# A change to a kernel

A Trainium2 kernel in raw Bass. Each change is traced through the code before it is run; then its result is given, and at the end why.

## The inputs

From the reference program:

~~~python
D_MODEL = 1024
BATCH = 1
SEQ = 512
DEPTH = 2
D_MIX = D_MODEL
NSA_HEADS = 6
NSA_KV_HEADS = 2
NSA_HPG = NSA_HEADS // NSA_KV_HEADS
NSA_DH = 64
NSA_CMP_LEN = 32
NSA_CMP_STRIDE = 16
NSA_SLC_LEN = 64
NSA_TOPN = 16
NSA_WINDOW = 512
NSA_Q_BLOCK = 64
NSA_FORCE = 1.0e4
MLA_HEADS = 6
MLA_Q_LORA = 256
MLA_KV_LORA = 128
MLA_NOPE = 64
MLA_ROPE = 32
MLA_VDIM = 64
MLA_Q_BLOCK = 128
ROPE_THETA = 10000.0
POOL_WINDOWS = (2, 4, 8, 16)
POOL_GROUP = 64
POOL_WIDTH = 4 * POOL_GROUP
D_FF = 4 * D_MODEL
EPS = 1e-6
NSA_Q_W = NSA_HEADS * NSA_DH
NSA_KV_W = 3 * 2 * NSA_KV_HEADS * NSA_DH
NSA_GATE_W = 3 * NSA_HEADS
IN_SPLITS = (NSA_Q_W, NSA_KV_W, NSA_GATE_W, MLA_Q_LORA, MLA_KV_LORA, MLA_ROPE, POOL_WIDTH)
P_IN = 384 + 768 + 18 + 256 + 128 + 32 + 256
kernel_name = 'hybrid_nsa_mla_pool_trunk'
_drawn_inputs = setup_inputs
def setup_inputs(seed: int = 0) -> dict:
    key = jax.random.key(seed)
    ks = jax.random.split(key, 20)
    f32 = jnp.float32
    def nrm(k, shape, s):
        return jax.random.normal(k, shape, f32) * s
    x = jax.random.normal(ks[0], (BATCH, SEQ, D_MODEL), f32)
    positions = (jnp.arange(SEQ, dtype=jnp.int32)[None, :]
                 + jax.random.randint(ks[1], (BATCH, 1), 0, 1024, dtype=jnp.int32))
    return {
        'x': x,
        'positions': positions,
        'ln1_g': 1.0 + nrm(ks[2], (DEPTH, D_MODEL), 0.05),
        'w_in': nrm(ks[3], (DEPTH, D_MODEL, P_IN), D_MODEL ** -0.5),
        'nsa_cmp_pos': nrm(ks[4], (DEPTH, 2, NSA_CMP_LEN, NSA_DH), 0.1),
        'nsa_cmp_w1': nrm(ks[5], (DEPTH, 2, NSA_CMP_LEN, NSA_DH, NSA_DH), (NSA_CMP_LEN * NSA_DH) ** -0.5),
        'nsa_cmp_w2': nrm(ks[6], (DEPTH, 2, NSA_DH, NSA_DH), NSA_DH ** -0.5),
        'mla_q_norm': 1.0 + nrm(ks[7], (DEPTH, MLA_Q_LORA), 0.05),
        'mla_w_qup': nrm(ks[8], (DEPTH, MLA_Q_LORA, MLA_HEADS * (MLA_NOPE + MLA_ROPE)), MLA_Q_LORA ** -0.5),
        'mla_kv_norm': 1.0 + nrm(ks[9], (DEPTH, MLA_KV_LORA), 0.05),
        'mla_w_kvup': nrm(ks[10], (DEPTH, MLA_KV_LORA, MLA_HEADS * (MLA_NOPE + MLA_VDIM)), MLA_KV_LORA ** -0.5),
        'pool_w': nrm(ks[11], (DEPTH, len(POOL_WINDOWS), POOL_GROUP, POOL_GROUP), POOL_GROUP ** -0.5),
        'pool_scale': 1.0 + nrm(ks[12], (DEPTH, POOL_WIDTH), 0.1),
        'w_out': nrm(ks[13], (DEPTH, D_MIX, D_MODEL), D_MIX ** -0.5),
        'ln2_g': 1.0 + nrm(ks[14], (DEPTH, D_MODEL), 0.05),
        'w_ff1': nrm(ks[15], (DEPTH, D_MODEL, D_FF), D_MODEL ** -0.5),
        'w_ff2': nrm(ks[16], (DEPTH, D_FF, D_MODEL), D_FF ** -0.5),
        'final_g': 1.0 + nrm(ks[17], (D_MODEL,), 0.05),
    }
def setup_inputs(seed=0):
    import zlib
    import numpy as np
    out = dict(_drawn_inputs(seed))
    spreads = {}
    factors = {'mla_q_norm': 8.0, 'mla_kv_norm': 5.174}
    for name, (base, spread) in spreads.items():
        noise = np.random.default_rng([zlib.crc32(name.encode()), seed]).standard_normal(out[name].shape)
        drawn = base * np.exp(spread * noise) if base else spread * noise
        out[name] = __import__('jax').numpy.asarray(drawn.astype(out[name].dtype))
    for name, factor in factors.items():
        out[name] = (out[name] * factor).astype(out[name].dtype)
    return out
~~~

## The kernel

This version passes the check below. Parts that the changes do not touch are left out, as marked.

~~~python
from contextlib import ExitStack
import numpy as np
import concourse.bass as bass
from concourse import mybir
ALU = mybir.AluOpType
ACT = mybir.ActivationFunctionType
AX_X = mybir.AxisListType.X
F32 = mybir.dt.float32
F32R = mybir.dt.float32r
BF16 = mybir.dt.bfloat16
I32 = mybir.dt.int32
P = 128
T = 512
TT = T // P
D = 1024
KT = D // P
DEPTH = 2
# ... lines 18 to 21 left out
NSA_H, NSA_G, NSA_HPG, DH = 6, 2, 3, 64
CMP_LEN, CMP_STRIDE, NB = 32, 16, 32
GATE_W = 3 * NSA_H
MLA_H, NOPE, ROPE, VD = 6, 64, 32, 64
QK = NOPE + ROPE
# ... lines 27 to 31 left out
IN_UNITS = [
# ... lines 33 to 38 left out
    [(C_Q + 256, 128)],
# ... lines 40 to 45 stand in the diff
JOBS = [("cq0", 0), ("cq1", 1), ("ncol", 7), ("post", 6), ("ckv", 2), ("nbc", 6), ("kr", 3),
# ... lines 47 to 52 left out
N_UNITS_ATT = 2 * NSA_H + MLA_H
# ... lines 54 to 66 left out
        JOBS += [(f"o{PAIR_OF[_s - 2]}", 6 + PAIR_OF[_s - 2] % 2)]
# ... lines 68 to 74 stand in the diff
G_LN2, G_NEXT, G_QN, G_KVN, G_PS = 0, KT, 2 * KT, 2 * KT + 2, 2 * KT + 3
# ... lines 76 to 81 stand in the diff
PW = 1280
# ... lines 83 to 97 left out
    def bank(self, name):
        return self.place[name][0]
    def before(self, name, l=0, c=0):
# ... lines 101 to 105 left out
PS = Psum()
class Chain:
    def __init__(self, eng, sem, per_layer, base=0):
        self.eng, self.sem, self.per, self.base, self.n, self.l = eng, sem, per_layer, base, 0, 0
    def layer(self, l):
        self.n, self.l = 0, l
    def link(self, ins):
        ins.then_inc(self.sem, 1)
        self.n += 1
        self.eng.wait_ge(self.sem, self.l * self.per + self.base + self.n)
def build(nc, x, positions, ln1_g, w_in, nsa_cmp_pos, nsa_cmp_w1, nsa_cmp_w2, mla_q_norm, mla_w_qup,
          mla_kv_norm, mla_w_kvup, pool_w, pool_scale, w_out, ln2_g, w_ff1, w_ff2, final_g,
          consts, tri, out):
    with ExitStack() as ctx:
# ... lines 120 to 124 left out
        def sb(name, shape, dt=F32):
            t = at_(name, shape, dt, top[0])
            t_off[name] = top[0]
            top[0] += -(-size(shape, dt) // 32) * 32
            return t
        t_off = {}
        def sem(name):
            return ctx.enter_context(nc.semaphore(name))
        xT = sb("xT", [P, KT, T])
        XH, XL = sb("XH", [P, KT, T], F32R), sb("XL", [P, KT, T], F32R)
        BH, BL = sb("BH", [P, KT, T], F32R), sb("BL", [P, KT, T], F32R)
        raw = sb("raw", [P, 2, KT, 256])
        WH, WL = sb("WH", [P, 2, KT, 256], F32R), sb("WL", [P, 2, KT, 256], F32R)
        io = sb("io", [P, TT, D])
        PT = sb("PT", [P, 2, PW])
        rs = sb("rs", [P, T])
        sqt = sb("sqt", [P, 3, T])
        costab, sintab = sb("costab", [P, T]), sb("sintab", [P, T])
# ... lines 143 to 149 stand in the diff
        kcv = sb("kcv", [P, 2, T + CMP_STRIDE])
        up = sb("up", [P, 2, T + CMP_STRIDE])
# ... lines 152 to 155 left out
        params, gl = sb("params", [P, PAR0 + DEPTH * PAR_L]), sb("gl", [P, PAR_L])
# ... lines 157 to 159 left out
        nmax, nms = sb("nmax", [P, 2, TT]), sb("nms", [P, 2, TT])
        ssum, fac = sb("ssum", [P, 2, TT]), sb("fac", [P, 2, TT])
        cmx, csm = sb("cmx", [P, 4 * NSA_H]), sb("csm", [P, 4 * NSA_H])
        assert top[0] <= nc.sbuf_usable_end, (top[0], nc.sbuf_usable_end)
        def over(name, shape, dt, host, skip=0):
            return at_(name, shape, dt, t_off[host] + skip)
        QM = over("QM", [P, MLA_H, T], F32, "XH")
        KM = over("KM", [P, MLA_H, T], F32, "XL")
# ... lines 168 to 173 stand in the diff
        pr = over("pr", [P, 2, PW], F32, "io")
# ... lines 175 to 180 left out
        krz, krt = over("krz", [P, T], F32, "PTc"), over("krt", [P, T], F32, "PTc", 2048)
# ... lines 182 to 190 stand in the diff
        def f32(ap):
            return ap.bitcast(F32)
        def rot(h):
            if h % 2:
                return up[64:96, 0, CMP_STRIDE:], up[64:96, 1, CMP_STRIDE:]
            return kcv[64:96, 0, 0:T], kcv[64:96, 1, 0:T]
        full = [sem(f"bank_full{b}") for b in range(8)]
        moved = [sem(f"bank_moved{b}") for b in range(8)]
# ... lines 199 to 204 stand in the diff
        zeros_set, pads_set, masks_set = sem("zeros_set"), sem("pads_set"), sem("masks_set")
        gl_ready = sem("gl_ready")
        xh_ready, xl_ready = sem("xh_ready"), sem("xl_ready")
# ... lines 208 to 214 stand in the diff
        gelu_arg, gelu_exp, hg_ready = sem("gelu_arg"), sem("gelu_exp"), sem("hg_ready")
        pool_add, pooled_ready = sem("pool_add"), sem("pooled_ready")
        qrot_ready, qm_ready = sem("qrot_ready"), sem("qm_ready")
        csub_ready, cexp_ready, cp_ready = sem("csub_ready"), sem("cexp_ready"), sem("cp_ready")
        max_ready, fac_ready, p_ready = sem("max_ready"), sem("fac_ready"), sem("p_ready")
# ... lines 220 to 225 left out
        def plain_waits(eng, *waits):
            values = [(s, eng.to_reg(v)) for s, v in waits]
            eng.wait_ge(const_loaded, 48)
            for s, v in values:
                eng.wait_ge(s, v)
        def free_before(name, l):
            return moved[PS.bank(name)], PS.before(name, l)
        def wait_full(eng, name, l=0, c=0):
            eng.wait_ge(full[PS.bank(name)], PS.before(name, l, c) + 1)
        def wait_moved(eng, name, l=0, c=0):
            eng.wait_ge(moved[PS.bank(name)], PS.before(name, l, c) + 1)
        def release(ins, name):
            ins.then_inc(moved[PS.bank(name)], 1)
# ... lines 239 to 256 stand in the diff
            par(0, ln1_g[0])
            for l in range(DEPTH):
# ... lines 259 to 261 left out
                par(b + G_QN, mla_q_norm[l])
# ... lines 263 to 270 stand in the diff
                                 src.rearrange("(k p) n -> p k n", p=P)).then_inc(raw_loaded[n % 2], 16)
                    col += width
            def load_in(n, l):
# ... lines 274 to 281 stand in the diff
                        src = w_ff2[l, bass.ds(c * D, D), 256 * (u - 4):256 * (u - 3)]
# ... lines 283 to 320 left out
        def _(pe):
            def begin(name, l=0, c=0):
                pe.wait_ge(moved[PS.bank(name)], PS.before(name, l, c))
                return psum[:, PS.bank(name), :]
            def done(mm, name):
                mm.then_inc(full[PS.bank(name)], 1)
            def three(o, wh, wl, h, lo, first, last):
                pe.matmul(o, wh, h, start=first, stop=False)
# ... lines 329 to 346 stand in the diff
                    mm = pe.matmul(o[:, t:t + 1], rs[:, t * P:(t + 1) * P], ones, start=True, stop=True)
# ... lines 348 to 351 left out
            pe.wait_ge(const_loaded, 48)
# ... lines 353 to 360 stand in the diff
                done(mm, f"p{m}")
            def attention(l):
# ... lines 363 to 378 stand in the diff
                        for t in range(TT):
                            wait_moved(pe, f"vm{t}", l)
                    for i, b, col, _ in S_TILES:
# ... lines 382 to 388 stand in the diff
                def transposes(u):
                    pe.wait_ge(p_ready, l * 4 * N_UNITS_ATT + 4 * (u + 1))
# ... lines 391 to 426 left out
                for s in range(N_UNITS_ATT + 2):
                    if s < N_UNITS_ATT:
                        scores(s)
                    if s == 0:
                        pe.wait_ge(cp_ready, l + 1)
                        pe.wait_ge(kr_spread, l + 1)
                        for b, n in ((0, 4), (1, 2)):
                            plain_waits(pe, free_before(f"ct{b}", l))
                            o = psum[:, PS.bank(f"ct{b}"), :]
                            for t in range(TT):
# ... lines 437 to 442 stand in the diff
                        values(s - 2)
# ... lines 444 to 446 left out
            def mixed(k, l):
                pe.wait_ge(bh_ready, l * B_PL + B_ORDER.index(k) + 1)
                wait_moved(pe, f"o{k}" if k < 6 else f"py{k - 6}", l)
            def gained(k, l):
# ... lines 451 to 457 stand in the diff
                for m in range(KT):
                    if m % 2 == 0:
                        unit_split(U_FF + 4 + m // 2, l, c)
# ... lines 461 to 468 stand in the diff
                plain_waits(pe, (small_loaded, (l + 1) * (16 * NSMALL)), free_before("post", l))
# ... lines 470 to 557 left out
                for t in range(TT):
# ... lines 559 to 576 stand in the diff
            pe.wait_ge(identr_ready, 1)
            pe.wait_ge(xl_ready, (2 * DEPTH + 1) * KT)
# ... lines 579 to 588 left out
        def _(act):
            def copy(o, i, **kw):
                return act.activation(o, i, ACT.Copy, **kw)
            def split_hi(n, l, job, c=None):
# ... lines 593 to 600 left out
                if n == 1:
# ... lines 602 to 622 stand in the diff
                    act.activation(BH[:, m, :], relu[:, m % 2, :], ACT.Square).then_inc(bh_ready, 1)
                    if m % 2:
                        split_hi(U_FF + m // 2 + 2, l, (f"f{m}", l, c), c)
                for m in range(KT):
                    if last:
                        wait_moved(act, f"g{m}", l, c)
                        prep(m, l * 2 + 2, gl[:, G_NEXT + m:G_NEXT + m + 1])
# ... lines 630 to 635 stand in the diff
                wait_full(act, "nbc", l)
                release(copy(rs[:], psum[:, PS.bank("nbc"), :]), "nbc")
                split_hi(3, l, ("kr", l))
                for k, (src, name) in enumerate(((cq[:, 0, :], "cq0"), (cq[:, 1, :], "cq1"), (ckv[:], "ckv"))):
# ... lines 640 to 651 stand in the diff
                    release(copy(gz[:, t, :], psum[:, PS.bank(f"v{t}"), 256:256 + GATE_W], scale=rcol[:, t:t + 1]),
# ... lines 653 to 655 left out
                act.activation(gates[:], gz[:], ACT.Exp, scale=-1.0).then_inc(gexp_ready, 1)
                split_hi(7, l, ("q1", l))
# ... lines 658 to 663 stand in the diff
# ... lines 664 to 675 left out
                for p in range(3):
                    wait_full(act, f"kn{p}", l)
# ... lines 678 to 683 stand in the diff
                    if 1 <= s <= N_UNITS_ATT:
                        u = s - 1
                        wait_full(act, f"t{u}a", l)
                        release(copy(PT[:, u % 2, 0:512], psum[:, 3, :]), f"t{u}a")
# ... lines 688 to 696 stand in the diff
# ... lines 697 to 721 left out
        def _(pool):
            chain = Chain(pool, pool_step, POOL_PL)
            def copy(o, i, r=slice(0, P)):
                one = ct[r, K_ONE:K_ONE + 1]
                for _ in i.shape[2:]:
# ... lines 727 to 743 stand in the diff
                if m == 0:
                    copy(rs[:], sqt[:, 0, :]).then_inc(sq_added, 1)
# ... lines 746 to 762 left out
            with pool.Fori(0, DEPTH) as l:
# ... lines 764 to 767 left out
                copy(kr[:, :, 32:48], kr[:, :, 16:32]).then_inc(kr_cols, 1)
# ... lines 769 to 775 stand in the diff
                for g in range(2):
                    copy(wq[:, g, :, QK:QK + 16], wq[:, g, :, QK - 16:QK])
                    copy(wq[:, g, :, QK + 16:P], wq[:, g, :, NOPE:NOPE + 16]).then_inc(wq_cols, 1)
# ... lines 779 to 785 stand in the diff
                E = T + CMP_STRIDE
                for k in range(2):
# ... lines 788 to 790 left out
                    if k:
                        chain.link(last)
                        chain.link(pool.tensor_tensor(pa[:, k, 8:E], pb[:, k, 8:E], pb[:, k, 4:E - 4], ALU.add))
                        last = pool.tensor_tensor(pb[64:P, k, 16:E], pa[64:P, k, 16:E], pa[64:P, k, 8:E - 8], ALU.add)
# ... lines 795 to 801 stand in the diff
                for h in range(MLA_H):
                    pool.wait_ge(qrot_ready, l * MLA_H + h + 1)
                    a, b = rot(h)
# ... lines 805 to 812 stand in the diff
# ... lines 813 to 822 left out
        def _(dve):
            chain = Chain(dve, dve_step, DVE_PL, DVE_PRE)
            def bank(name):
                return psum[:, PS.bank(name), :]
            def low(m, gain, need):
                dve.wait_ge(xh_ready, need)
                dve.scalar_tensor_tensor(out=XL[:, m, :], in0=xT[:, m, :], scalar=gain, in1=f32(XH[:, m, :]),
                                         op0=ALU.mult, op1=ALU.subtract).then_inc(xl_ready, 1)
# ... lines 831 to 842 left out
            def residual_norm(name, norm, spread, l=0):
# ... lines 844 to 848 left out
                if spread:
# ... lines 850 to 863 stand in the diff
# ... lines 864 to 870 left out
            for r, quarter in ((r0, 0.0), (r1, 0.25)):
# ... lines 872 to 877 left out
# ... lines 878 to 888 stand in the diff
# ... lines 889 to 894 left out
                for m in range(KT):
                    wait_full(dve, f"g{m}", l, c)
                    release(dve.tensor_tensor(xT[:, m, :], bank(f"g{m}"), xT[:, m, :], ALU.add), f"g{m}")
                    if last:
# ... lines 899 to 904 stand in the diff
# ... lines 905 to 908 left out
# ... lines 909 to 914 stand in the diff
# ... lines 915 to 927 left out
                dve.wait_ge(dve_step, l * DVE_PL + (DVE_PRE + chain.n))
                for t in range(2 * TT):
# ... lines 930 to 937 stand in the diff
# ... lines 938 to 955 left out
# ... lines 956 to 963 stand in the diff
                release(dve.tensor_copy(hx[:, 1, :], bank("hv")[0:DH, 0:2 * NB]), "hv")
                wait_moved(dve, "hk", l)
                wait_moved(dve, "hv", l)
# ... lines 967 to 979 stand in the diff
# ... lines 980 to 982 left out
                    dve.tensor_tensor(b, QM[96:128, h, :], sintab[96:128, :], ALU.mult).then_inc(qrot_ready, 1)
# ... lines 984 to 1008 left out
                for b in range(2):
                    wait_full(dve, f"cs{b}", l)
                    for t in range(TT):
                        w = 3 * NB
# ... lines 1013 to 1019 stand in the diff
# ... lines 1020 to 1039 left out
                    release(dve.tensor_copy(VM[:, t, :], bank(f"vm{t}")[:, 0:MLA_H * VD]), f"vm{t}")
# ... lines 1041 to 1055 stand in the diff
                    if 1 <= s <= N_UNITS_ATT:
                        u = s - 1
# ... lines 1058 to 1072 stand in the diff
                        dve.wait_ge(bh_ready, l * B_PL + 3 + pair)
# ... lines 1074 to 1102 left out
        for half in range(2):
# ... lines 1104 to 1107 left out
    half = ROPE // 2
# ... lines 1109 to 1128 left out
~~~

## The check

Each version is built for the chip and then run in the instruction-level simulator with its race detector on. The run must end, and the outputs must be finite and agree with the reference within bounds. A version can fail by a data race, a semaphore race, a deadlock, NaN or inf, wrong values, a read of memory that it has not written, or a refusal by the build. The simulator fills memory that was never written with NaN and refuses most reads of bytes that still belong to an earlier tile.

## Change 1, to the kernel above

~~~diff
--- before.py
+++ after.py
@@ -40,6 +40,7 @@
     [(C_POOL, 256)],
 ]
 IN_WIDTH = [256, 256, 256, 256, 256, 256, 128, 256]
+X_PIECES = 4
 U_OUT = len(IN_UNITS)
 U_FF = U_OUT + 4
 UNITS = U_FF + 8 * CHUNKS
@@ -68,7 +69,7 @@
 JOBS += [(f"x{m}", m % 4) for m in range(KT)]
 JOBS += [("ncol2", 7), ("nbc2", 6)]
 FF_JOBS = [(f"f{m}", m % 4) for m in range(KT)] + [(f"g{m}", m % 4) for m in range(KT)]
-PRE_JOBS = [("par", 7)] + [(f"p{m}", m % 4) for m in range(KT)]
+PRE_JOBS = [("par", 7)] + [(f"p{m}", m % 7) for m in range(KT)]
 POST_JOBS = [("ncol3", 7)] + [(f"y{n}", n) for n in range(2 * TT)]
 PAR0 = KT
 PAR_L = 2 * KT + 5
@@ -76,6 +77,7 @@
 K_ID, K_CM, K_RC, K_INVW, K_INVF, K_SIGN, K_ONE = 0, 128, 256, 288, 290, 291, 292
 K_W = 293
 S_TILES = [(3, 0, 0, 0), (2, 1, 0, 512), (0, 1, 384, 896), (1, 2, 0, 1024)]
+S_PSUM = {i: c for i, _, c, _ in S_TILES}
 S_COL = {i: c for i, _, _, c in S_TILES}
 T_TILES = [(0, 0, 0, 0), (1, 1, 0, 512), (3, 1, 384, 896), (2, 2, 0, 1024)]
 T_COL = {j: c for j, _, _, c in T_TILES}
@@ -143,7 +145,7 @@
         ct = sb("ct", [P, K_W])
         identb, trib = sb("identb", [P, P], BF16), sb("trib", [P, P], BF16)
         qT = sb("qT", [P, 3, T])
-        KN = sb("KN", [P, 2, 2, T])
+        KSH = sb("KSH", [P, 2, 2, T], F32R)
         VN = sb("VN", [P, TT, 256])
         gz, gates = sb("gz", [P, TT, GATE_W]), sb("gates", [P, TT, GATE_W])
         cq, ckv = sb("cq", [P, 2, T]), sb("ckv", [P, T])
@@ -168,6 +170,10 @@
         wq = over("wq", [P, 2, MLA_H, P], F32, "BH")
         wkv = over("wkv", [P, 2, MLA_H, 64], F32, "BH", 6144)
         w2 = over("w2", [DH, 3, DH], F32, "BH", 9216)
+        KSL = [over(f"KSL{b}", [P, 2, T], F32R, t, 6 * T * 4) for b, t in enumerate(("XH", "XL"))]
+        QS = [over(f"QS{h}", [P, T], F32R, "BL", h * T * 4) for h in range(4)] +\
+             [over(f"QS{h}", [P, T], F32R, "BH", (h - 2) * T * 4) for h in range(4, NSA_H)]
+        kraw = over("kraw", [P, 2, T], F32, "io", 10240)
         bcmp = over("bcmp", [P, 2, 16, 2 * NB], F32, "BL")
         sc = over("sc", [P, TT, NSA_H, NB], F32, "BL", 8192)
         hx, hg = (over(n, [DH, 2, 2 * NB], F32, "BL", 11264 + 512 * k) for k, n in enumerate(["hx", "hg"]))
@@ -182,9 +188,9 @@
         relu, asq = (over(n, [P, 2, T], F32, "io", k * 4096) for k, n in enumerate(["relu", "asq"]))
         prow = over("prow", [P, P], F32, "sqt")
         trif = over("trif", [P, P], F32, "sqt", 512)
-        posi = over("posi", [P, T], I32, "KN")
-        trig = over("trig", [P, 3, T], F32, "KN", 2048)
-        identr = over("identr", [P, P], F32R, "KN")
+        posi = over("posi", [P, T], I32, "KSH")
+        trig = over("trig", [P, 3, T], F32, "KSH", 2048)
+        identr = over("identr", [P, P], F32R, "KSH")
         ident = ct[:, K_ID:K_ID + P]
         ones = ct[:, K_ONE:K_ONE + 1]
         psum = ctx.enter_context(nc.psum_tensor("psum", [P, 8, 512], F32))
@@ -199,6 +205,7 @@
         x_loaded, par_loaded, const_loaded = sem("x_loaded"), sem("par_loaded"), sem("const_loaded")
         small_loaded, gate_loaded = sem("small_loaded"), sem("gate_loaded")
         raw_loaded = [sem(f"raw_loaded{s}") for s in range(2)]
+        w_lo0 = sem("w_lo0")
         w_hi, w_lo = sem("w_hi"), sem("w_lo")
         kr_cols = sem("kr_cols")
         wq_cols = sem("wq_cols")
@@ -208,7 +215,8 @@
         sq_ready, sq_added = sem("sq_ready"), sem("sq_added")
         rcol_ready, diag_ready, rb_ready = sem("rcol_ready"), sem("diag_ready"), sem("rb_ready")
         msq_ready, mdiag_ready = sem("msq_ready"), sem("mdiag_ready")
-        swap_ready = sem("swap_ready")
+        kh_ready, kl_ready = sem("kh_ready"), sem("kl_ready")
+        qh_ready, ql_ready = sem("qh_ready"), sem("ql_ready")
         gexp_ready, gates_ready = sem("gexp_ready"), sem("gates_ready")
         krot_ready, kr_spread = sem("krot_ready"), sem("kr_spread")
         bcmp_ready = sem("bcmp_ready")
@@ -239,18 +247,24 @@
         B_PL = KT + KT * CHUNKS
         B_ORDER = [6, 7, 0, 1, 2, 3, 4, 5]
         NSMALL = 15
-        DVE_PRE, DVE_PL = 19, 93
+        DVE_PRE, DVE_PL = 19, 99
         POOL_PRE, POOL_PL = 0, 5
+        def split_counts(n, l, c=0):
+            hi, lo = (1, 1) if n < 0 else (n + 3, n + 2)
+            return (w_hi, l * HI_PL + c * 8 + hi), (w_lo, l * UNITS + c * 8 + lo)
+        HI_PL = UNITS + 1
         def raw_count(n):
             return sum(len(IN_UNITS[k]) if k < U_OUT else 1 for k in range(n % 2, n + 1, 2))
         RAW_PL = [raw_count(UNITS - 2), raw_count(UNITS - 1)]
         block = ctx.enter_context(nc.Block())
         @block.sync
         def _(sp):
-            sp.dma_start(io[:], x[0].rearrange("(t p) d -> p t d", p=P)).then_inc(x_loaded, 16)
             sp.dma_start(ct[:], consts).then_inc(const_loaded, 16)
+            sp.dma_start(posi[:], positions.to_broadcast([P, T])).then_inc(const_loaded, 16)
             sp.dma_start(trif[:], tri).then_inc(const_loaded, 16)
-            sp.dma_start(posi[:], positions.to_broadcast([P, T])).then_inc(const_loaded, 16)
+            for k in range(X_PIECES):
+                cols = slice(k * D // X_PIECES, (k + 1) * D // X_PIECES)
+                sp.dma_start(io[:, :, cols], x[0, :, cols].rearrange("(t p) d -> p t d", p=P)).then_inc(x_loaded, 16)
             def par(row, src):
                 r = src.rearrange("(r p) -> r p", p=P)
                 sp.dma_start(prow[row:row + r.shape[0], :], r).then_inc(par_loaded, 16)
@@ -263,8 +277,7 @@
                 par(b + G_KVN, mla_kv_norm[l])
                 par(b + G_PS, pool_scale[l])
             def load(n, l, pieces):
-                need = max(n - 1, 0)
-                plain_waits(sp, (w_hi, l * UNITS + need), (w_lo, l * UNITS + need))
+                plain_waits(sp, *split_counts(n - 2, l), *([(w_lo0, l + 1)] if n == 2 else []))
                 col = 0
                 for src, width in pieces:
                     sp.dma_start(raw[:, n % 2, :, col:col + width],
@@ -274,8 +287,7 @@
                 load(n, l, [(w_in[l, :, a:a + w], w) for a, w in IN_UNITS[n]])
             def load_ff(l, c):
                 for u in range(8):
-                    v = l * UNITS + c * 8 + (U_FF + u - 1)
-                    plain_waits(sp, (w_hi, v), (w_lo, v))
+                    plain_waits(sp, *split_counts(U_FF + u - 2, l, c))
                     if u < 4:
                         src = w_ff1[l, :, bass.ds(c * D + 256 * u, 256)]
                     else:
@@ -329,18 +341,18 @@
                 pe.matmul(o, wl, h, start=False, stop=False)
                 return pe.matmul(o, wh, lo, start=False, stop=last)
             def unit_split(n, l, c=0):
-                v = l * UNITS + c * 8 + (n + 1)
-                pe.wait_ge(w_hi, v)
-                pe.wait_ge(w_lo, v)
-            def dense(name, slot, half, l, c=0, H=XH, L=XL, tiles=None):
-                o = begin(name, l, c)
-                for k in range(KT):
+                for s, v in split_counts(n, l, c):
+                    pe.wait_ge(s, v)
+            def dense(name, slot, half, l, c=0, H=XH, L=XL, tiles=None, order=range(KT), first=True, last=True):
+                o = begin(name, l, c) if first else psum[:, PS.bank(name), :]
+                for n, k in enumerate(order):
                     if tiles is not None:
                         tiles(k)
                     cols = slice(half * P, (half + 1) * P)
                     mm = three(o, WH[:, slot, k, cols], WL[:, slot, k, cols], H[:, k, :], L[:, k, :],
-                               k == 0, k == KT - 1)
-                done(mm, name)
+                               first and n == 0, last and n == len(order) - 1)
+                if last:
+                    done(mm, name)
             def columns(name, l=0):
                 o = begin(name, l)
                 for t in range(TT):
@@ -353,8 +365,8 @@
             pe.wait_ge(par_loaded, 16 * (1 + 5 * DEPTH))
             n = PAR0 + DEPTH * PAR_L
             done(pe.transpose(begin("par")[:, 0:n], prow[0:n, :], ct[0:n, K_ID:K_ID + n]), "par")
-            pe.wait_ge(x_loaded, 16)
             for m in range(KT):
+                pe.wait_ge(x_loaded, 16 * (m * X_PIECES // KT + 1))
                 o = begin(f"p{m}")
                 for t in range(TT):
                     mm = pe.transpose(o[:, t * P:(t + 1) * P], io[:, t, m * P:(m + 1) * P], ident)
@@ -363,16 +375,17 @@
                 def operands(u):
                     if u < 2 * NSA_H:
                         h, br = u // 2, u % 2
-                        r = (h % 2) * DH
-                        rows = slice(r, r + DH)
-                        return qT[rows, h // 2, :], KN[rows, br, int(h // NSA_HPG != h % 2), :]
+                        g = h // NSA_HPG
+                        return QS[h], (KSH[:, br, g, :], KSL[br][:, g, :])
                     h = u - 2 * NSA_H
-                    return QM[0:QK, h, :], KM[0:QK, h, :]
+                    return QM[0:QK, h, :], (KM[0:QK, h, :],)
                 def scores(u):
-                    q, k = operands(u)
+                    q, keys = operands(u)
                     if u == 0:
-                        wait_moved(pe, "q2", l)
-                        pe.wait_ge(swap_ready, l * 4 + 4)
+                        pe.wait_ge(kh_ready, l * 4 + 4)
+                        pe.wait_ge(kl_ready, l * 8 + 8)
+                    if u < 2 * NSA_H and u % 2 == 0:
+                        pe.wait_ge(ql_ready, l * NSA_H + u // 2 + 1)
                     if u == 2 * NSA_H:
                         pe.wait_ge(qm_ready, l * MLA_H + MLA_H)
                         pe.wait_ge(kr_spread, l + 1)
@@ -382,7 +395,8 @@
                         name = f"s{u}{'abc'[b]}"
                         o = begin(name, l) if col == 0 else psum[:, b, :]
                         n = P * (i + 1)
-                        pe.matmul(o[:, col:col + n], q[:, i * P:(i + 1) * P], k[:, 0:n], start=True, stop=False)
+                        for m, k in enumerate(keys):
+                            pe.matmul(o[:, col:col + n], q[:, i * P:(i + 1) * P], k[:, 0:n], start=m == 0, stop=False)
                         mm = pe.matmul(o[:, col + n - P:col + n], identb[:], trib[:], start=False, stop=True)
                         if col or b != 1:
                             done(mm, name)
@@ -437,6 +451,9 @@
                                 mm = pe.transpose(o[0:n * NB, t * P:(t + 1) * P],
                                                   sc[:, t, 4 * b:4 * b + n, :].rearrange("p h n -> p (h n)"), ident)
                             done(mm, f"ct{b}")
+                    if s == N_UNITS_ATT:
+                        unit_split(U_OUT, l)
+                        dense("x0", 0, 0, l, 0, BH, BL, lambda k: mixed(k, l), B_ORDER[:6], last=False)
                     if 1 <= s <= N_UNITS_ATT:
                         transposes(s - 1)
                     if s >= 2:
@@ -451,7 +468,7 @@
                 pe.wait_ge(xh_ready, l * 2 * KT + (k + 1))
                 pe.wait_ge(xl_ready, l * 2 * KT + (k + 1))
             def ff_chunk(l, c):
-                for m in range(KT):
+                for m in range(2, KT):
                     if m % 2 == 0:
                         unit_split(U_FF + m // 2, l, c)
                     dense(f"f{m}", (m // 2) % 2, m % 2, l, c)
@@ -461,8 +478,9 @@
                     dense(f"g{m}", (m // 2) % 2, m % 2, l, c, BH, BL,
                           (lambda k: hidden(k, l, c)) if m == 0 else None)
             with pe.Fori(0, DEPTH) as l:
+                pe.wait_ge(w_lo0, l + 1)
+                dense("cq0", 0, 0, l, tiles=lambda k: gained(k, l))
                 unit_split(0, l)
-                dense("cq0", 0, 0, l, tiles=lambda k: gained(k, l))
                 dense("cq1", 0, 1, l)
                 pe.wait_ge(sq_added, (l * 2 + 1) * KT)
                 columns("ncol", l)
@@ -559,18 +577,23 @@
                     done(pe.matmul(begin(f"vm{t}", l)[:, 0:MLA_H * VD], ckv[:, t * P:(t + 1) * P], wkv[:, 1, :, :].rearrange("p h c -> p (h c)"),
                                    start=True, stop=True), f"vm{t}")
                 attention(l)
-                for m in range(KT):
+                dense("x0", 0, 0, l, 0, BH, BL, lambda k: mixed(k, l), B_ORDER[6:], first=False)
+                for m in range(1, KT):
                     if m % 2 == 0:
                         unit_split(U_OUT + m // 2, l)
-                    dense(f"x{m}", (m // 2) % 2, m % 2, l, 0, BH, BL,
-                          (lambda k: mixed(k, l)) if m == 0 else None)
+                    dense(f"x{m}", (m // 2) % 2, m % 2, l, 0, BH, BL)
+                unit_split(U_FF, l)
+                dense("f0", 0, 0, l, tiles=lambda k: gained(KT + k, l))
                 pe.wait_ge(sq_added, (l * 2 + 2) * KT)
                 columns("ncol2", l)
+                dense("f1", 0, 1, l)
                 pe.wait_ge(diag_ready, l * 2 + 2)
                 spread("nbc2", 0, l)
-                plain_waits(pe, (xl_ready, (l * 2 + 2) * KT))
                 with pe.Fori(0, CHUNKS - 1) as c:
                     ff_chunk(l, c)
+                    unit_split(U_FF, l, c + 1)
+                    dense("f0", 0, 0, l, c + 1)
+                    dense("f1", 0, 1, l, c + 1)
                 ff_chunk(l, CHUNKS - 1)
             pe.wait_ge(sq_added, (2 * DEPTH + 1) * KT)
             columns("ncol3")
@@ -602,21 +625,23 @@
                     act.wait_ge(gate_loaded, (l + 1) * 16)
                     copy(GH[:], graw[:])
                     act.wait_ge(kr_cols, l * 3 + 3)
-                copy(WH[:, s, :, 0:w], raw[:, s, :, 0:w]).then_inc(w_hi, 1)
+                for a in ((0, P) if n == 0 else (0,)):
+                    b = P if n == 0 and a == 0 else w
+                    copy(WH[:, s, :, a:b], raw[:, s, :, a:b]).then_inc(w_hi, 1)
             def prep(m, norm, gain):
                 copy(XH[:, m, :], xT[:, m, :], scale=gain).then_inc(xh_ready, 1)
                 if m >= 2:
                     act.wait_ge(sq_added, norm * KT + (m - 1))
                 act.activation(sqt[:, m % 2, :], xT[:, m, :], ACT.Square).then_inc(sq_ready, 1)
-            wait_moved(act, "par")
-            act.wait_ge(masks_set, 1)
-            for m in range(KT):
-                wait_moved(act, f"p{m}")
-                prep(m, 0, params[:, m:m + 1])
             act.wait_ge(trig_arg, 1)
             act.activation(sintab[:], trig[:, 1, :], ACT.Sin).then_inc(sin_ready, 1)
             act.wait_ge(trig_arg, 2)
             act.activation(costab[:], trig[:, 2, :], ACT.Sin).then_inc(sin_ready, 1)
+            wait_moved(act, "par")
+            act.wait_ge(masks_set, 2)
+            for m in range(KT):
+                wait_moved(act, f"p{m}")
+                prep(m, 0, params[:, m:m + 1])
             def ff_chunk(l, c, last):
                 for m in range(KT):
                     wait_moved(act, f"f{m}", l, c)
@@ -630,6 +655,10 @@
                     if m % 2 and not (last and m // 2 >= 2):
                         split_hi(U_FF + 4 + m // 2 + 2, l, (f"g{m}", l, c), c)
             with act.Fori(0, DEPTH) as l:
+                def queries_high(h):
+                    rows = slice((h % 2) * DH, (h % 2) * DH + DH)
+                    wait_moved(act, f"q{h // 2}", l)
+                    copy(QS[h][rows, :], qT[rows, h // 2, :]).then_inc(qh_ready, 1)
                 split_hi(0, l, None)
                 split_hi(1, l, None)
                 split_hi(2, l, ("cq1", l))
@@ -640,12 +669,12 @@
                     wait_moved(act, name, l)
                     act.activation(sqt[:, k, :], src, ACT.Square).then_inc(msq_ready, 1)
                 split_hi(4, l, ("vc", l))
-                for br, name in ((0, "ks"), (1, "kw")):
-                    wait_moved(act, name, l)
-                    for r in range(2):
-                        copy(KN[(1 - r) * DH:(2 - r) * DH, br, 1, :], KN[r * DH:(r + 1) * DH, br, 0, :])\
-                            .then_inc(swap_ready, 1)
                 split_hi(5, l, ("kw", l))
+                wait_moved(act, "ks", l)
+                wait_moved(act, "kw", l)
+                for g, half in ((0, 0), (1, 1), (0, 1), (1, 0)):
+                    copy(KSH[half * DH:(half + 1) * DH, :, g, :], kraw[g * DH:(g + 1) * DH, :, :])\
+                        .then_inc(kh_ready, 1)
                 for t in range(TT):
                     wait_full(act, f"v{t}", l)
                     copy(VN[:, t, :], psum[:, PS.bank(f"v{t}"), 0:256], scale=rcol[:, t:t + 1])
@@ -658,6 +687,9 @@
                 act.wait_ge(gelu_arg, l + 1)
                 act.activation(hg[:], hg[:], ACT.Exp, scale=-2.0 * float(np.sqrt(2.0 / np.pi)))\
                    .then_inc(gelu_exp, 1)
+                wait_full(act, "hv", l)
+                for h in range(4):
+                    queries_high(h)
                 split_hi(8, l, ("q2", l))
                 split_hi(9, l, ("u1", l))
                 def up_q(h):
@@ -678,6 +710,10 @@
                     copy(KM[0:NOPE, 2 * p, :], psum[0:NOPE, PS.bank(f"kn{p}"), :])
                     release(copy(KM[0:NOPE, 2 * p + 1, :], psum[NOPE:P, PS.bank(f"kn{p}"), :]), f"kn{p}")
                 for s in range(N_UNITS_ATT + 3):
+                    if s == 2:
+                        wait_full(act, "vm3", l)
+                        queries_high(4)
+                        queries_high(5)
                     if s == 1:
                         wait_full(act, "ct0", l)
                         release(copy(PTc[:, 0, :], psum[:, PS.bank("ct0"), :]), "ct0")
@@ -688,9 +724,10 @@
                         wait_full(act, f"t{u}c", l)
                         release(copy(PT[:, u % 2, 1024:PW], psum[:, 5, 0:256]), f"t{u}c")
                     if s < N_UNITS_ATT:
-                        act.wait_ge(max_ready, l * N_UNITS_ATT + s + 1)
-                        scale = DH ** -0.5 if s < 2 * NSA_H else QK ** -0.5
-                        for i, b, col, pc in S_TILES:
+                        scale = 1.0 if s < 2 * NSA_H else QK ** -0.5
+                        for n, (i, b, col, pc) in enumerate(S_TILES):
+                            if n < 2:
+                                act.wait_ge(max_ready, l * 2 * N_UNITS_ATT + 2 * s + n + 1)
                             n = P * (i + 1)
                             e = act.activation(pr[:, s % 2, pc:pc + n], psum[:, b, col:col + n], ACT.Exp,
                                                bias=nms[:, s % 2, i:i + 1], scale=scale,
@@ -727,17 +764,16 @@
                     one = one.unsqueeze(1)
                 return pool.tensor_tensor(o, i, one.to_broadcast(list(i.shape)), ALU.mult)
             pool.memset(pw[:], 0.0).then_inc(zeros_set, 1)
-            pool.memset(kcv[:, :, T:], 0.0).then_inc(pads_set, 1)
-            pool.memset(up[:, :, 0:CMP_STRIDE], 0.0).then_inc(pads_set, 1)
+            pool.memset(kcv[:, :, T:], 0.0).then_inc(w_hi, 1)
+            pool.memset(up[:, :, 0:CMP_STRIDE], 0.0).then_inc(w_lo, 1)
             pool.wait_ge(const_loaded, 48)
-            pool.tensor_copy(identb[:], ident).then_inc(pads_set, 1)
+            pool.tensor_copy(identb[:], ident).then_inc(masks_set, 1)
             pool.tensor_copy(trib[:], trif[:]).then_inc(masks_set, 1)
             def split_lo(n, l, c=None):
-                v = l * UNITS + (n + 1)
-                pool.wait_ge(w_hi, v if c is None else v + c * 8)
+                pool.wait_ge(*split_counts(n, l, 0 if c is None else c)[0])
                 w = IN_WIDTH[n] if n < U_OUT else 256
-                s = n % 2
-                pool.tensor_tensor(WL[:, s, :, 0:w], raw[:, s, :, 0:w], f32(WH[:, s, :, 0:w]), ALU.subtract)\
+                s, a = n % 2, P if n == 0 else 0
+                pool.tensor_tensor(WL[:, s, :, a:w], raw[:, s, :, a:w], f32(WH[:, s, :, a:w]), ALU.subtract)\
                     .then_inc(w_lo, 1)
             def add_square(m, norm):
                 pool.wait_ge(sq_ready, norm * KT + (m + 1))
@@ -769,7 +805,7 @@
                 copy(kr[:, :, 48:64], kr[:, :, 0:16]).then_inc(kr_cols, 1)
                 pool.wait_ge(kr_cols, l * 3 + 2)
                 copy(kr[:, :, 64:128], kr[:, :, 0:64]).then_inc(kr_cols, 1)
-                pool.wait_ge(w_hi, l * UNITS + 2)
+                pool.wait_ge(*split_counts(1, l)[0])
                 pool.tensor_tensor(GL[:], graw[:], f32(GH[:]), ALU.subtract)
                 split_lo(1, l)
                 pool.wait_ge(small_loaded, (l + 1) * (16 * NSMALL))
@@ -779,7 +815,7 @@
                 split_lo(2, l)
                 split_lo(3, l)
                 pool.wait_ge(krot_ready, l + 1)
-                pool.wait_ge(w_lo, l * UNITS + 4)
+                pool.wait_ge(*split_counts(3, l)[1])
                 chain.link(pool.tensor_tensor(krt[64:96, :], krt[64:96, :], krz[64:96, :], ALU.add))
                 for n in range(4, 9):
                     split_lo(n, l)
@@ -795,7 +831,7 @@
                     last.then_inc(pool_add, 1)
                 pool.wait_ge(pool_add, l * 2 + 2)
                 split_lo(9, l)
-                pool.wait_ge(w_lo, l * UNITS + 10)
+                pool.wait_ge(*split_counts(9, l)[1])
                 copy(KM[64:96, :, :], krt[64:96, :].unsqueeze(1).to_broadcast([32, MLA_H, T]), slice(64, 96))\
                     .then_inc(kr_spread, 1)
                 pool.wait_ge(kr_spread, l + 1)
@@ -805,8 +841,9 @@
                     pool.tensor_tensor(QM[64:96, h, :], a, b, ALU.add).then_inc(qm_ready, 1)
                     pool.wait_ge(qm_ready, l * MLA_H + h + 1)
                 for u in range(N_UNITS_ATT):
-                    pool.wait_ge(fac_ready, l * N_UNITS_ATT + u + 1)
-                    for i, _, _, pc in S_TILES:
+                    for k, (i, _, _, pc) in enumerate(S_TILES):
+                        if k < 2:
+                            pool.wait_ge(fac_ready, l * 2 * N_UNITS_ATT + 2 * u + k + 1)
                         n = P * (i + 1)
                         p = pr[:, u % 2, pc:pc + n]
                         pool.tensor_tensor(p, p, fac[:, u % 2, i:i + 1].to_broadcast([P, n]), ALU.mult)\
@@ -850,14 +887,6 @@
                     for t in range(TT):
                         d = dve.tensor_scalar(sqt[:, 0, t * P:(t + 1) * P], ident, rcol[:, t:t + 1], None, ALU.mult)
                     d.then_inc(diag_ready, 1)
-            wait_full(dve, "par")
-            n = PAR0 + DEPTH * PAR_L
-            release(dve.tensor_copy(params[:], bank("par")[:, 0:n]), "par")
-            for m in range(KT):
-                wait_full(dve, f"p{m}")
-                release(dve.tensor_copy(xT[:, m, :], bank(f"p{m}")), f"p{m}")
-                wait_moved(dve, f"p{m}")
-                low(m, params[:, m:m + 1], m + 1)
             dve.wait_ge(const_loaded, 48)
             ang, r0, r1 = trig[:, 0, :], trig[:, 1, :], trig[:, 2, :]
             chain.base, two_pi = 0, 2.0 * np.pi
@@ -878,11 +907,20 @@
                 chain.link(dve.tensor_scalar(r, r, float(2.0 * np.pi * quarter), 3.1415925, ALU.add, ALU.min))
                 chain.link(dve.tensor_scalar(r, r, -3.1415925, None, ALU.max))
                 dve.tensor_scalar(r, r, 1.0, None, ALU.mult).then_inc(trig_arg, 1)
+            wait_full(dve, "par")
+            n = PAR0 + DEPTH * PAR_L
+            release(dve.tensor_copy(params[:], bank("par")[:, 0:n]), "par")
+            for m in range(KT):
+                wait_full(dve, f"p{m}")
+                release(dve.tensor_copy(xT[:, m, :], bank(f"p{m}")), f"p{m}")
+                wait_moved(dve, f"p{m}")
+                low(m, params[:, m:m + 1], m + 1)
             dve.wait_ge(sin_ready, 2)
             chain.link(dve.tensor_scalar(sintab[:], sintab[:], ct[:, K_SIGN:K_SIGN + 1], None, ALU.mult))
             assert chain.n == DVE_PRE, chain.n
             chain.base = DVE_PRE
-            dve.wait_ge(pads_set, 3)
+            dve.wait_ge(w_hi, 1)
+            dve.wait_ge(w_lo, 1)
             def ff_chunk(l, c, last):
                 for m in range(KT):
                     wait_full(dve, f"f{m}", l, c)
@@ -899,6 +937,9 @@
                         low(m, gl[:, G_NEXT + m:G_NEXT + m + 1], l * 2 * KT + (2 * KT + m + 1))
             with dve.Fori(0, DEPTH) as l:
                 chain.layer(l)
+                dve.wait_ge(w_hi, l * HI_PL + 2)
+                dve.tensor_tensor(WL[:, 0, :, 0:P], raw[:, 0, :, 0:P], f32(WH[:, 0, :, 0:P]), ALU.subtract)\
+                    .then_inc(w_lo0, 1)
                 plain_waits(dve, (xl_ready, (l * 2 + 1) * KT))
                 dve.tensor_copy(gl[:], params[:, bass.ds(l * PAR_L + PAR0, PAR_L)]).then_inc(gl_ready, 1)
                 dve.wait_ge(gl_ready, l + 1)
@@ -909,6 +950,16 @@
                 def scaled(name, o):
                     wait_full(dve, name, l)
                     release(dve.tensor_tensor(o, bank(name), rs[:], ALU.mult), name)
+                def queries(k):
+                    name = f"q{k}"
+                    wait_full(dve, name, l)
+                    release(dve.scalar_tensor_tensor(out=qT[:, k, :], in0=bank(name), scalar=DH ** -0.5, in1=rs[:],
+                                                     op0=ALU.mult, op1=ALU.mult), name)
+                def queries_low(h):
+                    r = (h % 2) * DH
+                    dve.wait_ge(qh_ready, l * NSA_H + h + 1)
+                    dve.tensor_tensor(QS[h][DH - r:2 * DH - r, :], qT[r:r + DH, h // 2, :], f32(QS[h][r:r + DH, :]),
+                                      ALU.subtract).then_inc(ql_ready, 1)
                 scaled("cq0", cq[:, 0, :])
                 scaled("cq1", cq[:, 1, :])
                 scaled("ckv", ckv[:])
@@ -930,8 +981,8 @@
                     d = dve.tensor_scalar(sqt[:, 1 + t // TT, (t % TT) * P:(t % TT + 1) * P], ident,
                                           rcol[:, TT + t:TT + t + 1], None, ALU.mult)
                 d.then_inc(mdiag_ready, 1)
-                scaled("ks", KN[:, 0, 0, :])
-                scaled("kw", KN[:, 1, 0, :])
+                scaled("ks", kraw[:, 0, :])
+                scaled("kw", kraw[:, 1, :])
                 wait_full(dve, "mbq", l)
                 for k in range(2):
                     d = dve.scalar_tensor_tensor(out=cq[:, k, :], in0=cq[:, k, :], scalar=gl[:, G_QN + k:G_QN + k + 1],
@@ -956,8 +1007,8 @@
                 dve.wait_ge(gexp_ready, l + 1)
                 chain.link(dve.tensor_scalar(gates[:], gates[:], 1.0, None, ALU.add))
                 dve.reciprocal(gates[:], gates[:]).then_inc(gates_ready, 1)
-                scaled("q0", qT[:, 0, :])
-                scaled("q1", qT[:, 1, :])
+                queries(0)
+                queries(1)
                 wait_full(dve, "hk", l)
                 release(dve.tensor_copy(hx[:, 0, :], bank("hk")[0:DH, 0:2 * NB]), "hk")
                 wait_full(dve, "hv", l)
@@ -967,13 +1018,27 @@
                 chain.link(dve.tensor_tensor(hg[:], hx[:], hx[:], ALU.mult))
                 chain.link(dve.tensor_scalar(hg[:], hg[:], 0.044715, 1.0, ALU.mult, ALU.add))
                 dve.tensor_tensor(hg[:], hg[:], hx[:], ALU.mult).then_inc(gelu_arg, 1)
-                scaled("q2", qT[:, 2, :])
+                queries(2)
                 dve.wait_ge(gelu_exp, l + 1)
                 chain.link(dve.tensor_scalar(hg[:], hg[:], 1.0, None, ALU.add))
                 chain.link(dve.reciprocal(hg[:], hg[:]))
                 dve.tensor_tensor(hg[:], hg[:], hx[:], ALU.mult).then_inc(hg_ready, 1)
+                for h in range(4):
+                    queries_low(h)
                 scaled("u0", up[:, 0, CMP_STRIDE:])
                 scaled("u1", up[:, 1, CMP_STRIDE:])
+                dve.wait_ge(kh_ready, l * 4 + 2)
+                for g in range(2):
+                    rows = slice(g * DH, (g + 1) * DH)
+                    for br in range(2):
+                        dve.tensor_tensor(KSL[br][rows, g, :], kraw[rows, br, :], f32(KSH[rows, br, g, :]), ALU.subtract)\
+                           .then_inc(kl_ready, 1)
+                for g in range(2):
+                    for br in range(2):
+                        if br == 0:
+                            dve.wait_ge(kl_ready, l * 8 + 2 * g + 2)
+                        dve.tensor_copy(KSL[br][(1 - g) * DH:(2 - g) * DH, g, :], KSL[br][g * DH:(g + 1) * DH, g, :])\
+                           .then_inc(kl_ready, 1)
                 def rotate(h):
                     wait_moved(dve, f"uq{h}", l)
                     if h >= 2:
@@ -1013,7 +1078,7 @@
                         d = dve.scalar_tensor_tensor(
                             out=sc[:, t, b:NSA_H:2, :],
                             in0=bank(f"cs{b}")[:, t * w:(t + 1) * w].rearrange("p (h n) -> p h n", n=NB),
-                            scalar=DH ** -0.5,
+                            scalar=1.0,
                             in1=ct[:, K_CM + t * NB:K_CM + (t + 1) * NB].unsqueeze(1).to_broadcast([P, 3, NB]),
                             op0=ALU.mult, op1=ALU.add)
                     release(d, f"cs{b}")
@@ -1041,15 +1106,24 @@
                 for s in range(N_UNITS_ATT + 3):
                     if s < N_UNITS_ATT:
                         k = s % 2
-                        for i, b, col, _ in S_TILES:
-                            if col == 0:
-                                wait_full(dve, f"s{s}{'abc'[b]}", l)
-                            n = P * (i + 1)
-                            d = dve.tensor_reduce(nmax[:, k, i:i + 1], psum[:, b, col:col + n], AX_X, ALU.max,
-                                                  negate=True)
-                        chain.link(d)
-                        scale = DH ** -0.5 if s < 2 * NSA_H else QK ** -0.5
-                        dve.tensor_scalar(nms[:, k, :], nmax[:, k, :], scale, None, ALU.mult).then_inc(max_ready, 1)
+                        nsa = s < 2 * NSA_H
+                        for b, tiles in (("a", (3,)), ("b", (2, 0)), ("c", (1,))):
+                            wait_full(dve, f"s{s}{b}", l)
+                            for i in tiles:
+                                col = S_PSUM[i]
+                                d = dve.tensor_reduce((nms if nsa else nmax)[:, k, i:i + 1],
+                                                      psum[:, "abc".index(b), col:col + P * (i + 1)], AX_X, ALU.max,
+                                                      negate=True)
+                            if b == "b":
+                                continue
+                            part = slice(3, 4) if b == "a" else slice(0, 3)
+                            if not nsa:
+                                chain.link(d)
+                                d = dve.tensor_scalar(nms[:, k, part], nmax[:, k, part], QK ** -0.5, None, ALU.mult)
+                            d.then_inc(max_ready, 1)
+                    if s == 2:
+                        queries_low(4)
+                        queries_low(5)
                     if s == 1:
                         wait_full(dve, "ct1", l)
                         release(dve.tensor_copy(PTc[0:2 * NB, 1, :], bank("ct1")[0:2 * NB, :]), "ct1")
@@ -1058,15 +1132,14 @@
                         wait_full(dve, f"t{u}b", l)
                         release(dve.tensor_copy(PT[:, u % 2, 512:1024], psum[:, 4, :]), f"t{u}b")
                     if s < N_UNITS_ATT:
-                        for b in "abc":
+                        for b, part in (("a", slice(3, 4)), ("c", slice(0, 3))):
                             wait_moved(dve, f"s{s}{b}", l)
-                        if s < 2 * NSA_H:
-                            chain.link(dve.reciprocal(fac[:, k, :], ssum[:, k, :]))
-                            col = 3 * (s // 2) + 1 + s % 2
-                            dve.tensor_tensor(fac[:, k, :], fac[:, k, :], gates[:, :, col], ALU.mult)\
-                               .then_inc(fac_ready, 1)
-                        else:
-                            dve.reciprocal(fac[:, k, :], ssum[:, k, :]).then_inc(fac_ready, 1)
+                            d = dve.reciprocal(fac[:, k, part], ssum[:, k, part])
+                            if nsa:
+                                chain.link(d)
+                                col = 3 * (s // 2) + 1 + s % 2
+                                d = dve.tensor_tensor(fac[:, k, part], fac[:, k, part], gates[:, part, col], ALU.mult)
+                            d.then_inc(fac_ready, 1)
                     u = s - 3
                     if u >= 0 and (u + 1 == N_UNITS_ATT or PAIR_OF[u + 1] != PAIR_OF[u]):
                         pair = PAIR_OF[u]
~~~

### Trace

1. The hunks in order.
 - `X_PIECES`; p-jobs move to banks 0..6; `S_PSUM` is added.
 - `KN` becomes `KSH` (F32R). `KSL` overlays XH/XL, `QS` overlays BL/BH, and `kraw` overlays io.
 - New semaphores are `w_lo0`, `kh_ready`, `kl_ready`, `qh_ready`, `ql_ready`. `DVE_PL` goes to 99, and `split_counts` and `HI_PL` are new.
 - SP loads consts first, then x in four DMAs on `x_loaded`.
 - PE: `dense` can be partial; p-jobs wait per piece; scores use QS, KSH and KSL; x0 starts early; f0/f1 are hoisted.
 - ACT: unit 0 is split in two, sines move first, and K/Q high copies appear.
 - Pool: pad increments move to `w_hi`/`w_lo`, the identb increment moves to `masks_set`, and the waits on `fac_ready` double.
 - DVE: the trig block moves first. It also gets the unit-0 low half, Q/K low parts, and max and fac in two parts.

2. Do the weight counts still agree? Pool's memsets give `w_hi` 1 and `w_lo` 1. Unit 0 adds two to `w_hi`, so it ends at 3 = n+3, and unit 5 ends at 8 = 5+3. Pool's low increments give n+2. A layer adds `HI_PL = UNITS + 1`, so layer 1's first half is `HI_PL + 2`, which is what DVE waits for. Could ACT's increment meet the pad wait `w_hi, 1`? `load(0)` takes `split_counts(-2)` = (1,1) before its DMA, and ACT's copy needs that data, so Pool's pad increments come first. This closes.

3. Unit 0's raw slot is now also read by DVE. `load(2)` waits for `(w_lo0, l + 1)` besides both unit-0 counts. PE's cq0 reads columns 0..127 after `w_lo0`, and cq1 follows `unit_split(0, l)`. Pool's `a = P` leaves DVE's half alone. In layer 1 DVE has already waited for g7 full, so PE's reads of WL slot 0 are done.

4. Overlays.
 - KSL occupies bytes 12288..16383 of XH and XL, and QM/KM end at 12288. DVE writes it after `scaled("u1", ...)`, whose full wait covers the last input projection.
 - QS0..3 occupy BL 0..8191, shared with bcmp. ACT waits for `hv` full first, and sc starts at 8192.
 - QS4 and QS5 occupy BH 4096..8191, over wq and wkv. `wait_full(act, "vm3", l)` precedes them.
 - BH rows 2 and 3 are rewritten for pairs 2 and 3, after units 8..11 have been scored.
 - kraw at io 10240..14335 clears pr, which ends at 10240. Other io overlays are left out of the print.

5. Is every byte of the new score operands written? For h=1, ACT writes QS1 rows 64..127 with q high, and DVE writes rows 0..63 with the remainder. KSH gets both halves for both groups through four copies. `kh_ready` ≥ 2 covers the halves where half equals g, exactly those DVE subtracts. KSL gets four subtractions and four copies, and PE waits for 8. The two inputs of each subtraction start on the same partition. KSH and KSL products with stacked high and low queries give the full product. The query prescale `DH ** -0.5` matches the exp scale 1.0 and the `sc` scalar 1.0.

6. Softmax halves. For s=0 the a-part brings `max_ready` to 1 and the c-part to 2. ACT waits 1 for tile 3 and 2 for tile 2. For s=17 the values are 35 and 36 = 2·18. Pool's `fac_ready` waits agree. Chain links: formerly 18+12 = 30, now 24 for NSA and 12 for MLA, or 36. 93+6 = 99, so the constant agrees.

7. The early x0. At s=18 PE opens bank 0 after the last `a` tile is moved, and reads mixed rows 6,7,0,1,2,3. Row 3 needs units 12 and 13, whose values were issued at s=14 and 15, so nothing later on PE is required. Transposes and values use banks 3..7, leaving the open bank alone. For f0 the counts `KT+k` are those of ln2. ACT's `split_hi` of unit 12 lies in omitted lines. The chunk loop's c+1 counts equal unit `U_FF+8` of chunk c.

8. Start-up masks. trif and prow share sqt. ACT's first square follows `masks_set` ≥ 2 and `par` moved, so both readers are finished. posi and trig overlay KSH and are consumed before kraw exists. p-jobs on banks 0..6 avoid par's bank 7, and p7 returns to bank 0 through `begin`.

9. The x load. Formerly one DMA gave `x_loaded` 16. Now SP issues four with no wait between them:
 `sp.dma_start(io[:, :, cols], ...).then_inc(x_loaded, 16)`
 and PE waits
 `pe.wait_ge(x_loaded, 16 * (m * X_PIECES // KT + 1))`.
 For m=0 and 1 that is 16, m=2 and 3 need 32, m=4 and 5 need 48, m=6 and 7 need 64. Does 16 mean piece 0 has landed? The Trainium skill's DMA page says each DMA's increment is a sum of separate completions by up to 16 engines, that completion is not FIFO per issuing engine, and that two DMAs in flight on one semaphore let early completions of the later one fill the count of the earlier.

10. Could something order the pieces? Between them SP has no `wait_ge`, and `plain_waits` comes only later. Piece 1's increments can therefore contribute to the value 16, while some of piece 0's bytes in io[:, :, 0:256] are still in flight, and PE's transposes for m=0 read them. Only the last value, 64, is unambiguous. By contrast `const_loaded` is awaited only at its total, 48, and `par_loaded` only at `16 * (1 + 5 * DEPTH)`. The intermediate waits on `x_loaded` are a new kind here, and no line closes them.

11. Weighing. Counts, overlays and operands close where printed. The lasting fault is the intermediate wait on a semaphore shared by four unordered DMAs. It lies at the first p-job and does not depend on data. A detector should report it as a wait that different increments can meet, before the unordered read of io matters as values. The remaining doubt is whether the simulator treats DMAs from one queue as ordered. The forecast is a semaphore race on `x_loaded`.

Verdict before the run: it fails with a semaphore race (chance of passing: 30 in 100).

### Result

The version failed with a semaphore race.

~~~text
SemaphoreRace: PE (I-533) waits for semaphore $116 x_loaded >= 16, which can be met by SP (I-134) (incremented it to 16) and also by SP (I-137) (incremented it to 64): on hardware the wait may pass after either.
~~~

## Trying a fix

Steps 9 and 10 found it: SP's I-134, which raises `x_loaded` to 16, is the first piece; I-137, which raises it to 64, is the fourth. PE's I-533 is the wait for 16. Each piece needs its own semaphore, awaited at its full 16.

~~~diff
--- before.py
+++ after.py
@@ -203,5 +203,6 @@
         full = [sem(f"bank_full{b}") for b in range(8)]
         moved = [sem(f"bank_moved{b}") for b in range(8)]
-        x_loaded, par_loaded, const_loaded = sem("x_loaded"), sem("par_loaded"), sem("const_loaded")
+        x_loaded = [sem(f"x_loaded{k}") for k in range(X_PIECES)]
+        par_loaded, const_loaded = sem("par_loaded"), sem("const_loaded")
         small_loaded, gate_loaded = sem("small_loaded"), sem("gate_loaded")
         raw_loaded = [sem(f"raw_loaded{s}") for s in range(2)]
@@ -265,5 +266,5 @@
             for k in range(X_PIECES):
                 cols = slice(k * D // X_PIECES, (k + 1) * D // X_PIECES)
-                sp.dma_start(io[:, :, cols], x[0, :, cols].rearrange("(t p) d -> p t d", p=P)).then_inc(x_loaded, 16)
+                sp.dma_start(io[:, :, cols], x[0, :, cols].rearrange("(t p) d -> p t d", p=P)).then_inc(x_loaded[k], 16)
             def par(row, src):
                 r = src.rearrange("(r p) -> r p", p=P)
@@ -367,5 +368,5 @@
             done(pe.transpose(begin("par")[:, 0:n], prow[0:n, :], ct[0:n, K_ID:K_ID + n]), "par")
             for m in range(KT):
-                pe.wait_ge(x_loaded, 16 * (m * X_PIECES // KT + 1))
+                pe.wait_ge(x_loaded[m * X_PIECES // KT], 16)
                 o = begin(f"p{m}")
                 for t in range(TT):
~~~

Each of the four semaphores has one DMA and one awaited value, 16, so no other piece can meet a wait. Tiles 2k and 2k+1 lie wholly in piece k. The patch costs three more semaphores. The remaining risk is a second fault hidden by this one, in the overlays on `io`, the early `x0`, or left-out lines. The printed counts agree, so a pass is more likely than not. Chance of passing: 73 in 100.

The patched version passed the check.

The run confirms the patch for this check; the patched version was not run on a chip. The patch cures the fault: each wait of PE for a piece now counts one DMA's full 16. The four loads still overlap, and PE may still start on the first piece before the others land, so nothing of the change is given up. No second fault of the kind that the forecast named showed.

## Why change 1 failed

The deciding rule is on the Trainium skill's DMA page: a DMA's 16 is counted up by engines that finish independently, so with two DMAs in flight on one semaphore the later one's early completions can fill the earlier one's count. Before the change a single DMA raised `x_loaded`, and PE waited for its full 16.

A chip could be harmed: that page reports partitions read stale on trn2, in one test program with two DMAs in flight on one semaphore. Here PE could transpose columns 0 to 255 of `io` before they land (not run).

The trace in hindsight. The forecast before the run was right. Steps 9 and 10 decided it.

Step 6 counts the chain links rightly: "formerly 18+12 = 30, now 24 for NSA and 12 for MLA". Formerly each of 18 units linked its maximum and the 12 NSA units linked one reciprocal, 30. Now the 12 NSA units link two reciprocals, 24, and the 6 MLA units two maxima, 12: 36, so 93 + 6 = 99 stands.

The result settles step 11's doubt whether the simulator treats DMAs of one queue as ordered: for these completion counts it does not. Steps 4 and 7 leaned partly on left-out lines, as they said; the pass of the patched version supports them.

To carry over. When several DMAs raise one semaphore, as the pieces of one load do here, check every wait below the final total. Such a wait says that the DMAs it counts have landed only where every later DMA on the semaphore is ordered after that wait or after the completion of the DMAs it counts.
